# A change to a kernel

A Trainium2 kernel in raw Bass. Each change is traced through the code before it is run; then its result is given, and at the end why.

## The inputs

From the reference program:

~~~python
D_MODEL = 2048
BATCH = 1
SEQ = 256
DEPTH = 1
HEAD_DIM = 128
N_MIX_HEADS = D_MODEL // HEAD_DIM
A_HEADS = N_MIX_HEADS // 4
B_HEADS = (N_MIX_HEADS - A_HEADS) // 2
C_HEADS = N_MIX_HEADS - A_HEADS - B_HEADS
A_DK = HEAD_DIM
A_DV = HEAD_DIM
A_W = A_HEADS * A_DK
B_W = B_HEADS * HEAD_DIM
C_W = C_HEADS * HEAD_DIM
MIX_W = A_W + B_W + C_W
IN_SPLITS = [A_W, A_W, A_W, A_W, B_W, B_W, B_W, B_HEADS, C_W, C_W, C_W]
IN_COLS = sum(IN_SPLITS)
A_CHUNK = 64
B_Q_BLOCK = 128
C_BLOCK = 256
C_TOPK = 3
C_Q_BLOCK = 64
D_FF = 5632
CONV_W = 3
PLE_DIM = 256
EPS = 1e-6
TINY = 1e-30
NEG = -1e30
MIX_WIDTH = D_MODEL
BLOCK = 128
SWA_HEADS = 16
SWA_KV_HEADS = 2
SWA_HEAD_DIM = 64
SWA_GROUP = SWA_HEADS // SWA_KV_HEADS
WINDOW = 128
REL_BUCKETS = 32
REL_MAX_DIST = 128
MLA_HEADS = 8
MLA_Q_RANK = 384
MLA_KV_RANK = 128
MLA_NOPE_DIM = 128
MLA_ROPE_DIM = 64
MLA_V_DIM = 128
MLA_QK_DIM = MLA_NOPE_DIM + MLA_ROPE_DIM
ROPE_THETA = 10000.0
D_FF_2 = 4 * D_MODEL
OFF_SWA_Q = 0
def setup_inputs(seed=0):
    out = dict(first_inputs(seed))
    for name, value in second_inputs(seed + 1).items():
        if name != "x":
            out[name + "_2"] = value
    return out
def setup_inputs(seed=0):
    import zlib
    import numpy as np
    out = dict(_drawn_inputs(seed))
    spreads = {}
    factors = {'attn_norm': 3.946,
     'fox_bf': 4.395,
     'hgrn_onorm': 8.0,
     'fox_qnorm': 8.0,
     'fox_knorm': 8.0,
     'moba_qnorm': 8.0,
     'moba_knorm': 8.0,
     'ffn_norm': 4.233,
     'conv_b': 8.0,
     'ple_norm': 64.0,
     'b_mod_2': 5.096,
     'attn_norm_g_2': 8.0,
     'swa_sinks_2': 200.0,
     'rel_bias_2': 12.301,
     'mla_q_norm_g_2': 31.587,
     'mla_kv_norm_g_2': 38.469,
     'mlp_norm_g_2': 22.836,
     'final_norm_g_2': 21.845}
    for name, (base, spread) in spreads.items():
        noise = np.random.default_rng([zlib.crc32(name.encode()), seed]).standard_normal(out[name].shape)
        drawn = base * np.exp(spread * noise) if base else spread * noise
        out[name] = __import__('jax').numpy.asarray(drawn.astype(out[name].dtype))
    for name, factor in factors.items():
        out[name] = (out[name] * factor).astype(out[name].dtype)
    return out
~~~

## The kernel

This version passes the check below. Parts that the changes do not touch are left out, as marked.

~~~python
from contextlib import ExitStack
import numpy as np
import concourse.bass as bass
from concourse import mybir
F32 = mybir.dt.float32
F32R = mybir.dt.float32r
ACT = mybir.ActivationFunctionType
ALU = mybir.AluOpType
AX = mybir.AxisListType
P = 128
T = 256
DM = 2048
KB = DM // P
EPS = 1e-6
TINY = 1e-30
NEG = -1e30
HD = 128
A_H, B_H, C_H = 4, 6, 6
D_FF = 5632
D_FF2 = 8192
SWA_H, SWA_D, SWA_KV = 16, 64, 2
MLA_H, MLA_N, MLA_R = 8, 128, 64
MLA_QR, MLA_KVR = 384, 128
REL = 32
LVL = [1, 2, 4, 8, 16, 32, 64]
LN_SPLIT = 2.0 ** -40
SLOPES = [float(np.float32(2.0) ** np.float32(-8.0 * (i + 1) / C_H)) for i in range(C_H)]
CH = 8
NC1 = D_FF // (CH * P)
CH_LAST = D_FF // P - CH * NC1
NC2 = D_FF2 // (CH * P)
U_A, U_B, U_C = 16, 19, 18
U_OUT = 8
U_FFN1 = 3 * D_FF // P
# ... lines 35 to 40 stand in the diff
HS = 4
LOOK = 3
NMOD = 2 * 6 * KB
MOD_SLOTS = 2
COLS = {}
_n = 0
for _name, _k in (("attn", 16), ("ffn", 16), ("ple", 16), ("attn2", 16), ("mlp2", 16), ("final", 16),
                  ("fq", 1), ("fk", 1), ("mq", 1), ("mk", 1), ("onorm", 1), ("lb", 4),
                  ("qn", 3), ("kvn", 1), ("bf", 1), ("sink", 16), ("eps", 1), ("bmod", 96), ("conv", 4 * (D_FF // P))):
    COLS[_name] = (_n, _k)
    _n += _k
NPAR = _n
HROWS = 32 + 2 * B_H
def stages(*names):
    return {n: i + 1 for i, n in enumerate(names)}
class Counts:
    def __init__(self, eng, **start):
        self.eng, self.n, self.i, self.per = eng, dict(start), None, {}
    def val(self, name, value):
        step = self.per.get(name, 0)
        return value + self.i * step if step else value
    def loop(self, times, body, **per):
        before = dict(self.n)
        with self.eng.Fori(0, times) as i:
            self.i, self.per = i, per
            body()
        up = {k: self.n[k] - before[k] for k in self.n}
        assert all(up[k] == per.get(k, 0) for k in up), (up, per)
        self.i, self.per = None, {}
        for k in up:
            self.n[k] = before[k] + times * up[k]
H_EXP, H_REC, H_KEY, H_LNIN, H_LN, H_SCAN, H_SIGQ, H_SILUQ = 10, (12, 14), 16, 18, 19, 21, 24, 26
H_V, H_LV, H_STEP, H_GATE = 28, 28, 4, 38
H_END = H_LV + H_STEP * (len(LVL) + 1)
def timed(*events):
    return stages(*[n for _, n in sorted(events, key=lambda e: e[0])])
HA = timed((H_EXP, "exp_nf"), (H_EXP, "lb_exp"), (H_LN, "ln"), (H_SIGQ, "sig_q"), (H_V + 1, "vtok"),
           *[(H_LV + H_STEP * n + 1, f"exp{m}") for n, m in enumerate(LVL + [128])], (H_GATE, "sig_g"),
           (H_END, "at01"), (H_END + 1, "sq"), (H_END + 2, "rms"))
HV = timed((H_EXP, "lb_d"), (H_LNIN, "ln_in"), (H_SCAN, "w_free_q"), (H_SILUQ, "silu_q"),
           *[(H_LV + H_STEP * n + d, f"{w}{m}") for n, m in enumerate(LVL + [128]) for d, w in ((0, "dec"), (1, "kq"))],
           (H_GATE + 1, "silu_g"), (H_END + 2, "rstd"), (H_END + 3, "done"))
HP = timed((H_V, "vT"), *[(H_LV + H_STEP * n, f"lvl{m}") for n, m in enumerate([0] + LVL + [128])],
           (H_END + 1, "o"), (H_END + 2, "var"), (H_END + 3, "rstd"))
def build(nc, a):
    ctx = ExitStack()
    with ctx:
        base = [16512]
        def at(name, shape, off_kb, dt=F32):
            return nc.alloc_sbuf_tensor_at(name, shape, dt, offset=base[0] + int(off_kb * 1024))
        def sem(name):
            return ctx.enter_context(nc.semaphore(name))
        raw = at("raw", [P, RAW, 2048], 0)
        wh = at("wh", [P, HS, 1024], 32, F32R)
        wl = at("wl", [P, HS, 1024], 48, F32R)
        modraw = at("modraw", [P, MOD_SLOTS, 1024], 64)
        cb = at("cb", [P, 2048], 72)
        tbias = at("tbias", [P, SWA_H, T], 112)
# ... lines 99 to 110 left out
        lat = at("lat", [P, 28, T], 148)
# ... lines 112 to 173 left out
        rel_dram = nc.dram_tensor("rel_rows", [SWA_H, 384], F32, kind="Internal").ap()
        c_dram = nc.dram_tensor("c_silu", [KB, P], F32, kind="Internal").ap()
        s_raw = [sem(f"raw_loaded{i}") for i in range(RAW)]
        s_round, s_split, s_used, s_evac = map(sem, ("hi_rounded", "lo_ready", "half_used", "block_taken"))
# ... lines 178 to 216 left out
        for name, nu, nb in (("A", U_A, 16), ("B", U_B, 19), ("C", U_C, 18), ("out", U_OUT, 16), ("outb", U_OUT, 16),
                             ("ffn1", U_FFN1 - KB // 4, 2 * (D_FF // P) + KB * NC1), ("plep", U_PLEP, 8),
                             ("down1", KB // 4, KB), ("pleg", U_PLEG, 16),
                             ("in2", U_IN2, U_IN2), ("uq", U_UQ, 6), ("ukv", U_UKV, 8),
# ... lines 221 to 223 left out
            b0 += nb
# ... lines 225 to 239 left out
            if kind == "eight":
                return [(h, [(t, t) for t in range(8)], True, True)]
            if kind == "quad":
                return [(2 * h + b, [(4 * b + k, k) for k in range(4)], True, True) for b in range(2)]
            raise ValueError(kind)
        NBLK = {"full": 1, "eight": 2, "quad": 4}
        XPAIR = [xs[:, k, :, :] for k in range(KB)]
        XFFN = XPAIR[0:8] + [xc[:, k, :, :] for k in range(8)]
        XP = [px[:, k, :, :] for k in range(2)]
        XD = [xd[:, k, :, :] for k in range(KB)]
        XOF = {"attn": XPAIR, "ffn": XFFN, "ple": XPAIR, "attn2": XD, "mlp2": XD}
        XLAT = [xlat[:, k, :, :] for k in range(4)]
        XMIX = {"out": [xm[:, k, :, :] for k in range(KB // 2)] + XPAIR[8:16], "out2": XPAIR[8:16] + XPAIR[0:8]}
        SCALED = {"B": U_A, "C": U_A + U_B, "out": U_A + U_B + U_C,
                  "pleg": U_A + U_B + U_C + 2 * (D_FF // P)}
        SCALED["in2"] = SCALED["pleg"] + U_PLEG
        SCALED["ffn2"] = SCALED["in2"] + U_IN2
        hpairs = lambda buf, n=CH: [buf[:, j, :, :] for j in range(n)]
        FIRST_BLOCKS, ENTRY_SUMS = 4, {5: (0, 1), 6: (2,), 7: (3,)}
        MOD_UNIT = 5
        JOB_LAG = 3
        LEVELS = LVL + [128]
        FOX_V, FOX_J, MOBA_N = 8, 13, 2 * U_C - 8
        MOBA_V = {30: 0, 34: 1}
        MIX_AT = 29
        MOBA_J = 1
        REL_AT, VT_AT, LAT, SWA_EARLY, SWA_J = 24, 8, 19, 6, 8
        MLA_J = 2
        SQ_EIGHT, SQ_QUAD, SQ_PLE = 5, 3, 10
        SUM_EIGHT, SUM_QUAD, SUM_PLE = (9, 13), (7,), (14, 22, 30)
        def share(n, i, first, end):
            i, m = i - first, end - first
            return range(n * i // m, n * (i + 1) // m) if 0 <= i < m else ()
        normed_in = lambda u: share(KB, u, 3, 14)
        LATE_MODS = 18
        POOL_MODS = NMOD - LATE_MODS
        fox_steps = lambda i: share(B_H + JOB_LAG, i, FOX_J, MOBA_N)
        moba_steps = lambda i: share(C_H + JOB_LAG, i, MOBA_J, 2 * U_OUT - 1)
        SWA_STEP = [SWA_J + 2 * s if s < SWA_EARLY else LAT + 2 + s - SWA_EARLY for s in range(SWA_H + JOB_LAG)]
        swa_steps = lambda i: [s for s, at_half in enumerate(SWA_STEP) if at_half == i]
        mla_steps = lambda i: share(MLA_H + JOB_LAG, i, MLA_J, 2 * U_OUT - 1)
        out_taken = lambda steps, i: [j - JOB_LAG for j in steps(i) if j >= JOB_LAG]
        qt = lambda t: slice(t * P, (t + 1) * P)
        into = lambda j, n: strip[:, 2 * B_H - 1 - j:2 * B_H - 1 - j + n]
        into2 = lambda j: strip2[:, 2 * B_H - 1 - j:2 * B_H - 1 - j + HROWS]
        spread2 = lambda j: pick[:, j:j + 1].to_broadcast([HROWS, P])
        spread = lambda j, n: ident[0:n, j:j + 1].to_broadcast([n, P])
        part = lambda t: slice(P * t, P * (2 * t + 1))
        keys = lambda t: P * (t + 1)
        def fox_job(h):
            sel = ident[0:B_H, h:h + 1]
            return dict(scores=lambda t: [(sec[:, S0 + h, qt(t)], sec[:, S0 + B_H + h, 0:keys(t)]),
                                          (sel.to_broadcast([B_H, P]), fnp[:, 1, 0:keys(t)])],
                        bias=causal, scale=1.0, slope=None, sink=None, row=lambda t: fqt[:, B_H * t + h:B_H * t + h + 1],
                        v=[vt[:, q, h * P:(h + 1) * P] for q in range(2)], rows=slice(0, P), out=mix[:, A_H + h, :])
        def moba_job(h):
            return dict(scores=lambda t: [(sec[:, S1 + h, qt(t)], sec[:, S1 + C_H + h, 0:keys(t)])],
                        bias=dist, scale=None, slope=SLOPES[h], sink=None,
# ... lines 298 to 307 stand in the diff
            r = slice(SWA_D * (h % 2), SWA_D * (h % 2) + SWA_D)
            kv = h % SWA_KV
            return dict(scores=lambda t: [(sec2[r, SWA_Q[h // 2], qt(t)], sec2[r, SWA_K, 0:keys(t)])],
                        bias=tbias[:, h, ::-1], scale=SWA_D ** -0.5, slope=None, sink=col("sink", h),
                        v=[vt[:, 0, q * P + kv * SWA_D:q * P + (kv + 1) * SWA_D] for q in range(2)],
                        rows=r, out=mix[r, h // 2, :])
        def mla_job(h):
            r = slice(MLA_R * (h % 2), MLA_R * (h % 2) + MLA_R)
            return dict(scores=lambda t: [(lat[:, QN + h, qt(t)], lat[:, KN + h, 0:keys(t)]),
                                          (lat[r, QR + h // 2, qt(t)], sec2[r, KR, 0:keys(t)])],
                        bias=causal, scale=(MLA_N + MLA_R) ** -0.5, slope=None, sink=None,
                        v=[vt[:, q, h * P:(h + 1) * P] for q in range(2)], rows=slice(0, P), out=mix[:, 8 + h, :])
        @block.sync
        def _(sp):
            def load_x(g):
                sp.dma_start(x[:, 4 * g:4 * g + 4, :], a["x"][:, 4 * g:4 * g + 4, :]).then_inc(s_x[g], 16)
            sp.dma_start(par[:, :], a["par"]).then_inc(s_par, 16)
            load_x(0)
            sp.dma_start(raw[:, 0, 0:1024], a["w"][0, :, 0:1024]).then_inc(s_w0, 16)
            load_x(1)
            sp.dma_start(raw[:, 0, 1024:2048], a["w"][0, :, 1024:2048]).then_inc(s_raw[0], 16)
            sp.dma_start(raw[:, 1, 0:1024], a["w"][1, :, 0:1024]).then_inc(s_w2, 16)
            sp.dma_start(raw[:, 1, 1024:2048], a["w"][1, :, 1024:2048]).then_inc(s_raw[1], 16)
            load_x(2)
            load_x(3)
            for u in range(2, RAW):
                sp.dma_start(raw[:, u, :], a["w"][u, :, :]).then_inc(s_raw[u], 16)
            for dst, src in ((ident[:, :], a["ident"]), (dist[:, :], a["dist"]), (causal[:, :], a["causal"])):
                sp.dma_start(dst, src).then_inc(s_const, 16)
            sp.dma_start(hmask[:, :, :], a["hmask"]).then_inc(s_hm, 16)
            rounds, rest = divmod(UNITS - RAW, RAW)
            with sp.Fori(0, rounds) as i:
                for r in range(RAW):
                    sp.wait_ge(s_split, i * (2 * RAW) + 2 * r + 2)
                    sp.dma_start(raw[:, r:r + 1, :],
                                 a["w"][bass.ds(i * RAW + (RAW + r), 1), :, :].rearrange("a p n -> p a n")
                                 ).then_inc(s_raw[r], 16)
            for r in range(rest):
                u = RAW * (rounds + 1) + r
                sp.wait_ge(s_split, 2 * (u - RAW) + 2)
                sp.dma_start(raw[:, r, :], a["w"][u, :, :]).then_inc(s_raw[r], 16)
            for q in range(4):
                sp.wait_ge(s_fin, q + 1)
                sp.dma_start(a["out"][:, 4 * q:4 * q + 4, :], y[:, 4 * q:4 * q + 4, :]).then_inc(s_out, 16)
            sp.wait_ge(s_out, 64)
        @block.gpsimd
        def _(pool):
            pool.dma_start(crow[:, :], a["c"]).then_inc(s_c, 16)
            pool.wait_ge(s_raw[1], 16)
            for n in range(MOD_SLOTS):
                pool.dma_start(modraw[:, n, :], a["wmod"][n, :, :]).then_inc(s_modl[n], 16)
            pool.wait_ge(s_crow, 1)
            pool.dma_start(c_dram, crow[:, :]).then_inc(s_cw, 16)
            pool.wait_ge(s_cw, 16)
            pool.dma_start(cb[:, :], bass.AP(tensor=c_dram.tensor, offset=0, ap=[[0, P], [1, KB * P]])).then_inc(s_cb, 16)
            with pool.Fori(0, POOL_MODS // MOD_SLOTS - 1) as i:
                for n in range(MOD_SLOTS):
                    pool.wait_ge(s_modu, i * MOD_SLOTS + n + 1)
# ... lines 366 to 380 left out
            for g in range(4):
                src = bass.AP(tensor=rel_dram.tensor, offset=g * 4 * 384, ap=[[1, P], [384, 4], [1, T]])
                pool.dma_start(tbias[:, 4 * g:4 * g + 4, :], src).then_inc(s_rb, 16)
# ... lines 384 to 389 left out
        def _(pe):
            c = Counts(pe, h=0, b=0, hp=0)
            def unit(kind, src, xwait=None, between=None, joined=False):
                for half in range(2):
# ... lines 394 to 398 left out
                    for bi, tiles, first, last in gemm_blocks(kind, half):
                        if first and b + bi >= 4:
                            pe.wait_ge(s_evac, c.val("b", b + bi - 3))
                        out = PS[(b + bi) % 4]
                        for n, (t, k) in enumerate(tiles):
# ... lines 404 to 407 left out
                            xh, xl, pair = src[k][:, 0, :], src[k][:, 1, :], src[k].rearrange("p a t -> p (a t)")
# ... lines 409 to 426 left out
            def early_sums(n, i, at):
                if i in at:
                    square_sums(n, at.index(i))
# ... lines 430 to 603 left out
            def eights(name, src, between, n):
                for u in range(U_OUT):
                    unit("eight", src[0:8], XS[name] if u == 0 else None, lambda q: between(2 * u + q))
                for u in range(U_OUT):
                    unit("eight", src[8:16], XS[name] + 8 if u == 0 else None,
                         lambda q: early_sums(n, 2 * u + q, SUM_EIGHT))
            eights("mix", XMIX["out"], moba, N_FFN)
            def down(buf):
                c.n["hp"] += CH
                pe.wait_ge(s_h, c.val("hp", c.n["hp"]))
                for _ in range(KB // 2):
                    unit("eight", hpairs(buf))
            def ups(src, n=CH, name=None, late_sums=None, joined=False):
                for j in range(n):
                    unit("full", src, XS[name] if name and j == 0 else None, joined=joined)
# ... lines 619 to 623 left out
            for _ in range(NC1 - 1):
# ... lines 625 to 631 left out
            for _ in range(2 * U_PLEP):
                hh, b = c.n["h"], c.n["b"]
                pe.wait_ge(s_split, hh + 1)
                for q in range(2):
                    pe.wait_ge(s_evac, b + q - 3)
                    for r in range(2):
                        out = PS[(b + q) % 4][:, r * T:(r + 1) * T]
                        for k in range(2):
                            w = slice((4 * q + 2 * r + k) * P, (4 * q + 2 * r + k + 1) * P)
                            hi, lo = wh[:, hh % HS, w], wl[:, hh % HS, w]
                            nc.tensor.matmul(out, hi, XP[k][:, 0, :], start=k == 0, stop=False)
                            nc.tensor.matmul(out, hi, XP[k][:, 1, :], start=False, stop=False)
                            m = nc.tensor.matmul(out, lo, XP[k][:, 0, :], start=False, stop=k == 1)
                m.then_inc(s_used, 1)
                c.n["h"] += 1
                c.n["b"] += 2
            pe.wait_ge(s_h, CH * NC1 + CH_LAST)
            c.n["hp"] += CH_LAST
            for u in range(KB // 4):
                unit("quad", hpairs(hs, CH_LAST), between=lambda q: early_sums(N_PLE, 2 * u + q, SUM_QUAD), joined=True)
            def pleg(i):
                early_sums(N_ATTN2, i, SUM_PLE)
                if i == REL_AT:
                    pe.wait_ge(s_rl, 32)
                    nc.tensor.matmul(PS[5][0:SWA_H, 0:384], relb[:, :], oneh[:, :], start=True, stop=True).then_inc(s_rp, 1)
            for u in range(U_PLEG):
                unit("full", XPAIR, XS["ple"] if u == 0 else None, lambda q: pleg(2 * u + q))
                for g in ((1, 2), (3,))[u] if u < 2 else ():
                    square_sums(N_PLE, g)
            def swa(i):
                if i == 4:
                    square_sums(N_ATTN2, 3)
                if i == VT_AT:
                    pe.wait_ge(s_rr, 1)
                    pe.wait_ge(s_evac, FIRST["in2"][1] + SWA_V + 1)
                    for t in range(2):
                        m = nc.tensor.transpose(PS[7][:, qt(t)], sec2[:, SWA_V, qt(t)], ident[:, :])
                    m.then_inc(s_vT, 1)
                if i == LAT + 1:
                    pe.wait_ge(s_hsq, 13)
                    pe.wait_ge(s_oe, J_SWA + SWA_EARLY - JOB_LAG)
                    for k in range(3):
                        m = nc.tensor.matmul(PS[7][:, 0:T], ones[:, :], hsq4[:, k, :], start=k == 0, stop=k == 2)
                    m.then_inc(s_hss, 1)
                    nc.tensor.matmul(PS[7][:, T:2 * T], ones[:, :], hsq4[:, 3, :], start=True, stop=True).then_inc(s_hss, 1)
                for j in swa_steps(i):
                    if j == JOB_LAG:
                        pe.wait_ge(s_vt, 7)
                    if j == SWA_EARLY:
                        pe.wait_ge(s_hrms, 4)
                    if j % 2 == 0 and j < SWA_H:
                        pe.wait_ge(s_evac, FIRST["in2"][1] + SWA_Q[j // 2] + 1)
                    job_step(J_SWA, swa_job, SWA_H, j)
            pe.wait_ge(s_sh, 2)
            for u in range(U_IN2):
                unit("full", XD, XS["attn2"] if u == 0 else None, lambda q: swa(2 * u + q), True)
            pe.wait_ge(s_cl, 3)
            for n in range(2 * (U_UQ + U_UKV)):
                swa(2 * U_IN2 + n)
                r = n - ROPE_AT
                if 0 <= r < len(ROPE):
                    if r == 0:
                        pe.wait_ge(s_cs, 32)
                        pe.wait_ge(s_lg, J_MLA)
                    if r >= 2:
# ... lines 697 to 707 stand in the diff
                        out = PS[(b + q) % 4][:, r * T:(r + 1) * T]
                        for k, pair in enumerate(src):
                            t = (2 * q + r) * len(src) + k
                            hi, lo = wh[:, hh % HS, t * P:(t + 1) * P], wl[:, hh % HS, t * P:(t + 1) * P]
                            nc.tensor.matmul(out, hi, pair[:, 0, :], start=k == 0, stop=False)
                            nc.tensor.matmul(out, hi, pair[:, 1, :], start=False, stop=False)
                            m = nc.tensor.matmul(out, lo, pair[:, 0, :], start=False, stop=k == len(src) - 1)
                m.then_inc(s_used, 1)
                c.n["h"] += 1
                c.n["b"] += nb
            def mla(i):
                if i == 0:
                    pe.wait_ge(s_evac, FIRST["out2"][1])
                    pe.wait_ge(s_oe, J_MLA)
                if i < MLA_H // 2:
                    v_transposes(7, lat[:, VN:VN + MLA_H, :], i)
                for j in mla_steps(i):
                    if j == 0:
                        pe.wait_ge(s_kvr, len(ROPE))
                    job_step(J_MLA, mla_job, MLA_H, j)
            eights("mix2", XMIX["out2"], mla, N_MLP2)
            pe.wait_ge(s_sh, 4)
            ups(XD, name="mlp2", late_sums=N_MLP2, joined=True)
            ups(XD, joined=True)
            pe.wait_ge(s_xs, XS["mlp2n"] + KB)
            for _ in range(NC2 // 2 - 1):
                for q in range(2):
                    down(hs2[q])
                    ups(XPAIR)
            down(hs2[0])
            c.n["hp"] += CH
            pe.wait_ge(s_h, c.n["hp"])
            def token_sums(src, first, last):
                for t in range(2):
                    m = nc.tensor.matmul(PS[4 + t][:, 0:1], src[:, qt(t)], ones[:, 0:1], start=first, stop=last)
                m.then_inc(s_ssq, 1)
            def final_sums(i):
                if i in SUM_EIGHT:
                    g = SUM_EIGHT.index(i)
                    pe.wait_ge(s_sqs, 4 * N_FINAL + g + 1)
                    token_sums(sqs[:, g, :], g == 0, False)
            for u in range(KB // 2):
                unit("eight", hpairs(hs2[1]), between=lambda q: final_sums(2 * u + q))
            assert c.n["h"] == 2 * UNITS and c.n["b"] == FIRST["end"][1]
            pe.wait_ge(s_sqs, 4 * N_FINAL + 3)
            token_sums(sqs[:, 2, :], False, False)
            for k in range(4):
                pe.wait_ge(s_lsq, k + 1)
                token_sums(sq[:, 1, k, :], False, k == 3)
            pe.wait_ge(s_rcol, 1)
            for t in range(2):
                m = nc.tensor.matmul(PS[6][:, qt(t)], rcol[:, t:t + 1].to_broadcast([P, P]), ident[:, :], start=True, stop=True)
            m.then_inc(s_rrow, 1)
        @block.scalar
        def _(act):
            c = Counts(act, h=0, b=0, t=0, g=0, y=0, k=0)
            def rnd(h):
                if h < 2 * UNITS:
                    u = h // 2
                    if h == 0:
                        act.wait_ge(s_w0, 16)
                    elif h == 2:
                        act.wait_ge(s_w2, 16)
                    elif h in (1, 3):
                        act.wait_ge(s_raw[u], 16)
                    elif h % 2 == 0:
                        v = 16 * (u // RAW + 1)
                        act.wait_ge(s_raw[u % RAW], v + c.i * (c.per["h"] * 16 // (2 * RAW)) if c.per else v)
                    if h >= HS:
                        act.wait_ge(s_used, c.val("h", h - HS + 1))
                    nc.scalar.activation(wh[:, h % HS, :], raw[:, u % RAW, (h % 2) * 1024:(h % 2 + 1) * 1024],
                                         ACT.Copy).then_inc(s_round, 1)
            def step(after=None, between=None, first=None, late=None):
                for q in range(2):
                    if first and q == 0:
                        first()
                    rnd(c.n["h"] + LOOK)
                    c.n["h"] += 1
                    if after and q == 0:
                        after()
                    if late and q == 1:
                        late()
                    if between:
                        between(q)
            def half_copy(tmps):
                n = c.n["t"]
                act.wait_ge(s_used, c.val("h", c.n["h"]))
                slots = tmps.shape[1]
                if n >= slots:
                    act.wait_ge(s_scl, c.val("t", n - slots + 1))
                nc.scalar.activation(tmps[:, n % slots, :], PS[c.n["b"] % 4][:, T:2 * T], ACT.Copy).then_inc(s_hc, 1)
                c.n["t"] += 1
                c.n["b"] += 1
            low_half = lambda: half_copy(tk)
            low_half_a = lambda: half_copy(tk_a)
            def steps(n):
                for _ in range(n):
                    step()
            def latent_take(n):
                b, q = FIRST["uq"][1] + sum(LATENT_BANKS[:n]), LATENT_BANKS[n] - 1
                act.wait_ge(s_used, c.n["h"])
                act.wait_ge(s_evac, b)
                nc.scalar.activation(LATENT_DST[n][q], PS[(b + q) % 4][:, :], ACT.Copy).then_inc(s_evac, 1)
            def squares(n, g):
                if 4 * n + g >= 2:
                    act.wait_ge(s_sqs, 4 * n + g - 1)
                nc.scalar.activation(sq[:, g % 2, :, :], x[:, 4 * g:4 * g + 4, :], ACT.Square).then_inc(s_sq, 1)
            def early_squares(n, i, first, every, ready):
                g, r = divmod(i - first, every)
                if r == 0 and 0 <= g < 3:
                    ready(g)
                    squares(n, g)
            def root_table():
                nc.scalar.activation(small[:, 36:37], col("eps"), ACT.Sqrt)
            def root(n):
                act.wait_ge(s_ssq, 4 * n + 4)
                nc.scalar.activation(RSTD[n][:, 0:T], PS[4][:, 0:T], ACT.Sqrt, scale=1.0 / DM, bias=col("eps")).then_inc(s_rms, 1)
            def hi_x(name, ks):
                for k in ks:
                    nc.scalar.activation(XOF[name][k][:, 0, 0:T], x[:, k, :], ACT.Copy, scale=GAIN[name][:, k:k + 1]
                                         ).then_inc(s_yh, 1)
            def shift_hi(n, shift):
                act.wait_ge(s_mod, n + 1)
                nc.scalar.activation(xd[:, :, 0, T:T + 2], shift.unsqueeze(2).to_broadcast([P, KB, 2]), ACT.Copy
                                     ).then_inc(s_sh, 1)
            def hi_normed(ks):
                for k in ks:
                    act.wait_ge(s_yn, k + 1)
                    nc.scalar.activation(xs[:, k, 0, :], yn[:, k % 4, :], ACT.Identity, bias=SH2[:, k:k + 1]
                                         ).then_inc(s_yh, 1)
            def his(phase, dsts, srcs):
                act.wait_ge(s_used, 2 * FIRST[phase][0])
                for d, s in zip(dsts, srcs):
                    nc.scalar.activation(d[:, 0, :], s, ACT.Copy).then_inc(s_yh, 1)
            def add_bias(phase, j, dst, fn=ACT.Identity):
                act.wait_ge(s_scl, SCALED[phase] + j + 1)
                nc.scalar.activation(dst, tb[:, j % 2, 0:T], fn, bias=tb[:, j % 2, T:T + 1]).then_inc(s_evac, 1)
            def head_norm(m, s0, i):
                if 0 <= i < 3:
                    for j in (2 * i, 2 * i + 1):
                        if j >= 2:
                            act.wait_ge(s_hss, 6 * m + j - 1)
                        nc.scalar.activation(hsq[:, j % 2, :], sec[:, s0 + 2 * j:s0 + 2 * j + 2, :]
                                             .rearrange("p a t -> p (a t)"), ACT.Square).then_inc(s_hsq, 1)
                if i == 3:
                    act.wait_ge(s_hss, 6 * m + 6)
                    nc.scalar.activation(hrs[:, :], PS[6][0:HROWS, 0:T], ACT.Sqrt, scale=1.0 / HD,
                                         bias=col("eps")[0:HROWS, :]).then_inc(s_hrms, 1)
            def v_copy(n, g, bank=None):
                act.wait_ge(s_vT, n + g + 1)
                nc.scalar.activation(vt[:, :, 2 * g * P:(2 * g + 2) * P],
                                     PS[6 + g % 2 if bank is None else bank][:, :].rearrange("p (t c) -> p t c", t=2), ACT.Copy).then_inc(s_vt, 1)
            def job_step(j0, make, n, j):
                if 0 <= j - 3 < n:
                    d, J = make(j - 3), j0 + j - 3
                    act.wait_ge(s_pv, J + 1)
                    nc.scalar.activation(d["out"], PS[7][d["rows"], 0:T], ACT.Copy).then_inc(s_oe, 1)
                if 0 <= j - 2 < n:
                    J = j0 + j - 2
                    act.wait_ge(s_tr, J + 1)
                    if J >= 2:
                        act.wait_ge(s_pv, J - 1)
                    nc.scalar.activation(probT[:, J % 2, :], PS[6][:, 0:3 * P], ACT.Copy).then_inc(s_pt, 1)
# ... lines 871 to 995 left out
            def eights(phase, jobs_done, between, n, into_next, mixed, begin=None):
# ... lines 997 to 1000 left out
                def second(i):
                    if i:
                        act.wait_ge(s_evac, b + i)
                        hi_x(into_next, [i - 1])
                    early_squares(n, i, SQ_EIGHT, 4, lambda g: act.wait_ge(s_evac, b + 4 * g + 4))
# ... lines 1006 to 1010 left out
                act.wait_ge(s_evac, b + KB)
# ... lines 1012 to 1057 left out
            for _ in range(NC1 - 1):
# ... lines 1059 to 1066 left out
            def proj_take(n):
                act.wait_ge(s_used, c.n["h"])
                act.wait_ge(s_evac, FIRST["plep"][1] + 2 * n)
                for q in range(2):
                    nc.scalar.activation(mix[:, 4 * n + 2 * q:4 * n + 2 * q + 2, :].rearrange("p a t -> p (a t)"),
                                         PS[(FIRST["plep"][1] + 2 * n + q) % 4][:, :], ACT.Copy).then_inc(s_evac, 1)
# ... lines 1073 to 1082 left out
            def last_down(i):
                if i:
                    act.wait_ge(s_evac, b + 2 * i)
                    hi_x("ple", (2 * i - 2, 2 * i - 1))
                early_squares(N_PLE, i, SQ_QUAD, 2, lambda g: act.wait_ge(s_evac, b + 4 * g + 4))
            for u in range(KB // 4):
                step(between=lambda q: last_down(2 * u + q))
            act.wait_ge(s_evac, b + KB)
# ... lines 1091 to 1118 left out
            def swa(i):
# ... lines 1120 to 1129 left out
                for k in (0, 1, 2) if i == LAT + 5 else (3,) if i == LAT + 6 else ():
                    act.wait_ge(s_qk, 2 + k // 3)
                    nc.scalar.activation(XLAT[k][:, 0, :], sec2[:, CQ + k, :], ACT.Copy).then_inc(s_ch, 1)
# ... lines 1133 to 1138 left out
                if i == LAT - 1:
                    act.wait_ge(s_evac, FIRST["in2"][1] + CKV + 1)
# ... lines 1141 to 1144 left out
            for n in range(len(LATENT_BANKS)):
# ... lines 1146 to 1152 left out
            latent_take(len(LATENT_BANKS) - 1)
# ... lines 1154 to 1168 left out
            def relu2(n):
# ... lines 1170 to 1173 left out
                act.wait_ge(s_evac, FIRST["ffn2"][1] + n + 1)
# ... lines 1175 to 1186 left out
            for _ in range(NC2 // 2 - 2):
                ffn2_body(lambda: h_hi(hs2[1], CH - 1))
            downs2(lambda: h_hi(hs2[1], CH - 1))
            def weighted(k):
                act.wait_ge(s_evac, FIRST["end"][1] - KB + k + 1)
# ... lines 1192 to 1196 left out
            def final(i):
                if i:
                    weighted(i - 1)
                early_squares(N_FINAL, i, SQ_EIGHT, 4, lambda g: act.wait_ge(s_evac, FIRST["end"][1] - KB + 4 * g + 4))
# ... lines 1201 to 1210 left out
        def _(dve):
# ... lines 1212 to 1238 left out
            def take(dst):
                nc.vector.tensor_reduce(dst, bank()[:, :].rearrange("p (a t) -> p t a", a=2), AX.X, ALU.add
                                        ).then_inc(s_evac, 1)
            def take_scaled(dst, tmps, by):
# ... lines 1243 to 1245 left out
                nc.vector.tensor_tensor(tmp, bank()[:, 0:T], tmp, ALU.add).then_inc(s_evac, 1)
                dve.wait_ge(s_evac, c.val("b", c.n["b"]))
# ... lines 1248 to 1252 left out
            def add_joined(ks):
                for k in ks:
                    nc.vector.tensor_tensor(x[:, k, :], bank()[:, 0:T], x[:, k, :], ALU.add).then_inc(s_evac, 1)
                dve.wait_ge(s_evac, c.n["b"])
            def add_blocks(ks, gate=None):
                bs = [bank() for _ in ks]
                for q in range(2):
# ... lines 1260 to 1268 left out
                    else:
                        for i in ins:
                            i.then_inc(s_evac, 1)
# ... lines 1272 to 1312 left out
            def take_rstd(phase, j, by):
                if j >= 2:
                    dve.wait_ge(s_evac, FIRST[phase][1] + j - 1)
                nc.vector.tensor_tensor(tb[:, j % 2, :], bank()[:, 0:T + 2], by[:, :], ALU.mult).then_inc(s_scl, 1)
            def lo(ready, pair, src, shift=None):
                dve.wait_ge(s_yh, ready + 1)
                hi = pair[:, 0, :].bitcast(F32)
                if shift is None:
                    m = nc.vector.tensor_tensor(pair[:, 1, :], src, hi, ALU.subtract)
                else:
                    m = nc.vector.scalar_tensor_tensor(pair[:, 1, :], src, shift, hi, ALU.add, ALU.subtract)
# ... lines 1324 to 1422 left out
            def decays(k):
# ... lines 1424 to 1433 left out
                mask = hmask[:, 0 if prev == 0 else 1 + LVL.index(prev), :].unsqueeze(1).to_broadcast([P, A_H, P])
# ... lines 1435 to 1447 left out
            def hgrn(i):
# ... lines 1449 to 1458 left out
                if i in H_REC:
                    n = 2 * H_REC.index(i)
# ... lines 1461 to 1635 left out
            for _ in range(NC1 - 1):
# ... lines 1637 to 1646 left out
            dve.wait_ge(s_evac, FIRST["down1"][1])
# ... lines 1648 to 1701 left out
            def swa(i):
# ... lines 1703 to 1708 left out
                for k in range(2):
# ... lines 1710 to 1719 left out
                    if i == LAT + 6 + k:
                        for j in (3,) if k else range(3):
                            dve.wait_ge(s_ch, j + 1)
                            nc.vector.tensor_tensor(XLAT[j][:, 1, :], sec2[:, CQ + j, :], XLAT[j][:, 0, :].bitcast(F32),
# ... lines 1724 to 1736 left out
            def latent_take(n):
                if LATENT_BANKS[n] == 2:
                    b = FIRST["uq"][1] + sum(LATENT_BANKS[:n])
                    dve.wait_ge(s_evac, b)
                    nc.vector.tensor_copy(LATENT_DST[n][0], PS[b % 4][:, :]).then_inc(s_evac, 1)
# ... lines 1742 to 1752 left out
            for n in range(len(LATENT_BANKS)):
                half((lambda: latent_take(n - 1)) if n else None, after=lambda: (swa(2 * U_IN2 + n), rope(n - ROPE_AT)),
                     pre=lambda: swa_jobs(2 * U_IN2 + n))
                c.n["b"] += LATENT_BANKS[n]
            tail(lambda: latent_take(len(LATENT_BANKS) - 1))
# ... lines 1758 to 1766 left out
            dve.wait_ge(s_evac, FIRST["out2"][1])
            eights("out2", J_END, mla, mla_jobs, N_MLP2, "mlp2", G1, lambda: shift_lo(1, SH2))
            def relu2(j):
# ... lines 1770 to 1772 left out
                dve.wait_ge(s_evac, c.val("b", c.n["b"]))
# ... lines 1774 to 1806 left out
            for _ in range(NC2 // 2 - 2):
# ... lines 1808 to 1817 left out
                nc.vector.tensor_tensor(b, b, PS[6][:, 0:T].unsqueeze(1).to_broadcast([P, 4, T]), ALU.mult).then_inc(s_fin, 1)
_OUT = "out_0_dram"
def kernel(**inputs):
    import concourse.bacc as bacc
    from concourse.bass_utils import run_bass_kernel_spmd as run
    i = {k: np.asarray(v) for k, v in inputs.items()}
    f32 = np.float32
    def feature_major(m):
        return np.ascontiguousarray(m.T.reshape(-1, P, m.shape[0]).transpose(1, 0, 2))
    def tiles(m):
        k, n = m.shape
        return m.reshape(k // P, P, n // P, P).transpose(2, 1, 0, 3)
    w = np.zeros((UNITS, P, 2, 8, P), f32)
    at = [0]
    def put(t, per_half):
        b, _, k, _ = t.shape
        if per_half == 0:
            w[at[0]:at[0] + b] = t.reshape(b, P, 2, 8, P)
            at[0] += b
        else:
            t = t.reshape(b // (2 * per_half), 2, per_half, P, k, P).transpose(0, 3, 1, 2, 4, 5)
            n = t.shape[0]
            w[at[0]:at[0] + n, :, :, 0:per_half * k] = t.reshape(n, P, 2, per_half * k, P)
            at[0] += n
    def row_halves_apart(n):
        t = w[0:n].transpose(2, 0, 1, 3, 4).copy()
        w[0:n] = t.reshape(n, 2, P, 8, P).transpose(0, 2, 1, 3, 4)
    w_in = i["w_in"][0]
    a_w, b_w, c_w = A_H * HD, B_H * HD, C_H * HD
    o = 4 * a_w + 3 * b_w
    put(tiles(w_in[:, a_w:2 * a_w]), 0)
    row_halves_apart(A_H)
    put(tiles(w_in[:, 0:a_w]), 0)
    put(tiles(w_in[:, 2 * a_w:o]), 0)
    put(tiles(w_in[:, o:o + P]), 0)
    put(tiles(w_in[:, o + B_H:o + B_H + 3 * c_w]), 0)
    for k in (0, KB // 2):
        put(tiles(i["w_out"][0])[:, :, k:k + KB // 2, :], 1)
    gate, up, down = (i[k][0] for k in ("w_gate", "w_up", "w_down"))
    n = CH * P
    for c in range(NC1 + 1):
        put(tiles(gate[:, c * n:(c + 1) * n]), 0)
        if c:
            put(tiles(down[(c - 1) * n:c * n, :]), 1)
        put(tiles(up[:, c * n:(c + 1) * n]), 0)
    put(tiles(i["w_ple_proj"][0]), 4)
    put(tiles(down[NC1 * n:, :]), 2)
    put(tiles(i["w_ple_gate"][0]), 0)
    w2 = i["w_in_2"][0]
    q, kv = SWA_H * SWA_D, SWA_D
    kr = q + 2 * SWA_KV * kv + MLA_QR + MLA_KVR
    lat = q + 2 * SWA_KV * kv
    order = [g * (SWA_H // SWA_KV) + j for j in range(SWA_H // SWA_KV) for g in range(SWA_KV)]
    swa_cols = np.concatenate([np.arange(h * SWA_D, (h + 1) * SWA_D) for h in order])
    w2q = w2[:, swa_cols]
    put(tiles(np.concatenate([w2[:, q + SWA_KV * kv:lat], w2[:, q:q + SWA_KV * kv], w2q[:, 0:3 * P], w2[:, lat:kr],
                              w2q[:, 3 * P:q], w2[:, kr:], w2[:, kr:]], axis=1)), 0)
    uq = i["w_uq_2"][0].reshape(MLA_QR, MLA_H, MLA_N + MLA_R)
# ... lines 1876 to 1881 stand in the diff
    ff1, ff2 = i["w_ff1_2"][0], i["w_ff2_2"][0]
    for c in range(NC2 + 2):
        if c >= 2:
            put(tiles(ff2[(c - 2) * n:(c - 1) * n, :]), 1)
        if c < NC2:
            put(tiles(ff1[:, c * n:(c + 1) * n]), 0)
    assert at[0] == UNITS
    par = np.zeros((P, NPAR), f32)
    def param(name, v):
        o, k = COLS[name]
        par[:, o:o + k] = v.reshape(k, P).T
    for name, key in (("attn", "attn_norm"), ("ffn", "ffn_norm"), ("ple", "ple_norm"), ("attn2", "attn_norm_g_2"),
                      ("mlp2", "mlp_norm_g_2"), ("final", "final_norm_g_2"), ("fq", "fox_qnorm"), ("fk", "fox_knorm"),
                      ("mq", "moba_qnorm"), ("mk", "moba_knorm"), ("onorm", "hgrn_onorm"), ("lb", "lb_logits"),
                      ("qn", "mla_q_norm_g_2"), ("kvn", "mla_kv_norm_g_2"), ("bmod", "b_mod_2")):
        param(name, i[key])
    par[0:B_H, COLS["bf"][0]] = i["fox_bf"][0]
    par[:, COLS["eps"][0]] = EPS
    par[:, COLS["sink"][0]:COLS["sink"][0] + SWA_H] = i["swa_sinks_2"].reshape(-1)[order]
    taps = np.concatenate([i["conv_w"][0], i["conv_b"]], axis=0).reshape(4, -1, P)
    par[:, COLS["conv"][0]:] = taps.transpose(2, 1, 0).reshape(P, -1)
    p_, j_ = np.arange(P)[:, None], np.arange(T)[None, :]
    seen = j_ <= P + p_
    dist = np.where(seen, -(P + p_ - j_), -1e33).astype(f32)
    causal = np.where(seen, 0.0, NEG).astype(f32)
    s_, t_ = np.arange(P)[:, None], np.arange(P)[None, :]
    hmask = np.stack([s_ == t_] + [(s_ // (2 * m) == t_ // (2 * m)) & (s_ // m % 2 == 0) & (t_ // m % 2 == 1)
                                   for m in LVL], axis=1).astype(f32)
    d = 2 * P - 1 - np.arange(3 * P)
    ok = (d >= 0) & (d < P)
    nf = np.maximum(d, 1).astype(f32)
    far = REL // 2 + (np.log(nf / f32(REL // 2)) / f32(np.log(P / (REL // 2))) * f32(REL // 2)).astype(np.int32)
    bucket = np.where(ok, np.where(d < REL // 2, d, np.minimum(far, REL - 1)), REL)
    oneh = (np.arange(REL + 1)[:, None] == bucket[None, :]).astype(f32)
    rel = np.concatenate([i["rel_bias_2"][:, order], np.full((1, SWA_H), NEG, f32)], axis=0)
    half = MLA_R // 2
    freq = f32(10000.0) ** (-np.arange(half, dtype=f32) / f32(half))
    ang = (np.arange(T, dtype=f32)[None, :] * freq[:, None])[np.arange(P) % half]
    sign = np.where(np.arange(P) % MLA_R < half, -1.0, 1.0).astype(f32)[:, None]
    cossin = np.stack([np.cos(ang), sign * np.sin(ang)], axis=1).astype(f32)
    swap = np.where(np.arange(P) % MLA_R < half, np.arange(P) + half, np.arange(P) - half)
    perm = (np.arange(P)[:, None] == swap[None, :]).astype(f32)
    arrays = {
        "w": w.reshape(UNITS, P, 2048),
        "wmod": np.ascontiguousarray(i["w_mod_2"][0].T).reshape(6 * KB, P, 2, 1024).transpose(0, 2, 1, 3).reshape(NMOD, P, 1024),
        "x": feature_major(i["x"][0]), "p": feature_major(i["p"][0, 0]),
        "c": i["c_2"].reshape(KB, P),
        "par": par, "ident": np.eye(P, dtype=f32), "dist": dist, "causal": causal, "hmask": hmask,
        "rel": rel, "oneh": np.concatenate([oneh[:, 382::-1], oneh[:, 383:]], axis=1), "cossin": cossin, "perm": perm,
    }
    nc = bacc.Bacc("TRN2", target_bir_lowering=False, num_devices=1)
    aps = {}
    for name, v in arrays.items():
        arrays[name] = v = np.ascontiguousarray(v)
        aps[name] = nc.dram_tensor(f"in_{name}", v.shape, mybir.dt.from_np(v.dtype), kind="ExternalInput").ap()
    aps["out"] = nc.dram_tensor(_OUT, (P, KB, T), F32, kind="ExternalOutput").ap()
    build(nc, aps)
    r = run(nc, [{f"in_{k}": v for k, v in arrays.items()}], core_ids=[0])
    got = r.results[0][_OUT]
    return got.transpose(2, 1, 0).reshape(1, T, DM)
~~~

## The check

Each version is built for the chip and then run in the instruction-level simulator with its race detector on. The run must end, and the outputs must be finite and agree with the reference within bounds. A version can fail by a data race, a semaphore race, a deadlock, NaN or inf, wrong values, a read of memory that it has not written, or a refusal by the build. The simulator fills memory that was never written with NaN and refuses most reads of bytes that still belong to an earlier tile.

## Change 1, to the kernel above

~~~diff
--- before.py
+++ after.py
@@ -35,6 +35,7 @@
 U_PLEP, U_PLEG = 2, 16
 U_IN2 = 15
 U_UQ, U_UKV = 3, 2
+KEY_HALVES = (0, 0, 1, 0, 1, 0, 1, 0, 1, 0)
 U_FFN2 = 2 * D_FF2 // P
 UNITS = U_A + U_B + U_C + 2 * U_OUT + U_FFN1 + U_PLEP + U_PLEG + U_IN2 + U_UQ + U_UKV + 2 * U_OUT + U_FFN2
 RAW = 4
@@ -298,10 +299,11 @@
                         v=[vt[:, q, h * P:(h + 1) * P] for q in range(2)], rows=slice(0, P), out=mix[:, A_H + B_H + h, :])
         SWA_V, SWA_K, SWA_Q, CQ, CKV, KR = 0, 1, (2, 3, 4, 9, 10, 11, 12, 13), 5, 8, 14
         QN, QR, KN, VN = 0, 8, 12, 20
-        LATENT_BANKS = [1] * (2 * U_UQ) + [2] * (2 * U_UKV)
-        _dst = [lat[:, o + q:o + q + 2, :].rearrange("p a t -> p (a t)")
-                for o, n in ((QR, 4), (QN, 8), (VN, 8), (KN, 8)) for q in range(0, n, 2)]
-        LATENT_DST = [_dst[sum(LATENT_BANKS[:n]):sum(LATENT_BANKS[:n + 1])] for n in range(len(LATENT_BANKS))]
+        LATENT_BANKS = [2 if key else 1 for key in KEY_HALVES]
+        FIRST_KEY = KEY_HALVES.index(1)
+        _dst = [iter([lat[:, o + q:o + q + 2, :].rearrange("p a t -> p (a t)") for o, n in parts for q in range(0, n, 2)])
+                for parts in (((QR, 4), (QN, 8)), ((VN, 8), (KN, 8)))]
+        LATENT_DST = [[next(_dst[key]) for _ in range(1 + key)] for key in KEY_HALVES]
         ROPE = [sec2[:, KR, :]] + [lat[:, QR + q, :] for q in range(4)]
         ROPE_AT = 2
         def swa_job(h):
@@ -697,11 +699,11 @@
                         pe.wait_ge(s_kvr, r - 1)
                     pe.wait_ge(s_evac, FIRST["uq"][1] + (r + 1) // 2)
                     nc.tensor.matmul(PS[4 + r % 2][:, 0:T], perm[:, :], ROPE[r], start=True, stop=True).then_inc(s_pm, 1)
-                if n == 2 * U_UQ:
+                if n == FIRST_KEY:
                     pe.wait_ge(s_cl, 4)
                 hh, b, nb = c.n["h"], c.n["b"], LATENT_BANKS[n]
                 pe.wait_ge(s_split, hh + 1)
-                src = XLAT[0:3] if n < 2 * U_UQ else XLAT[3:4]
+                src = XLAT[3:4] if KEY_HALVES[n] else XLAT[0:3]
                 for q in range(nb):
                     pe.wait_ge(s_evac, b - 3 if nb == 1 else b - 2)
                     for r in range(2):
@@ -1876,6 +1878,11 @@
     put(tiles(np.concatenate([uq[:, :, MLA_N:].reshape(MLA_QR, -1), uq[:, :, :MLA_N].reshape(MLA_QR, -1)], axis=1)), 2)
     ukv = i["w_ukv_2"][0].reshape(MLA_KVR, MLA_H, MLA_N + HD)
     put(tiles(np.concatenate([ukv[:, :, MLA_N:].reshape(MLA_KVR, -1), ukv[:, :, :MLA_N].reshape(MLA_KVR, -1)], axis=1)), 4)
+    first = at[0] - U_UQ - U_UKV
+    halves = w[first:at[0]].transpose(0, 2, 1, 3, 4).reshape(-1, P, 8, P).copy()
+    turn = [iter(range(0, 2 * U_UQ)), iter(range(2 * U_UQ, 2 * (U_UQ + U_UKV)))]
+    for h, key in enumerate(KEY_HALVES):
+        w[first + h // 2, :, h % 2] = halves[next(turn[key])]
     w_out2 = np.concatenate([i["w_out_2"][0][swa_cols], i["w_out_2"][0][q:]], axis=0)
     for k in (0, KB // 2):
         put(tiles(w_out2)[:, :, k:k + KB // 2, :], 1)
~~~

### Trace

**Step 1. The diff, hunk by hunk.**
- Hunk 1: `KEY_HALVES` is added, with six zeros and four ones. It fixes the order of the ten latent halves.
- Hunk 2: `LATENT_BANKS` and `LATENT_DST` follow that order, and `FIRST_KEY` is 2. These touch the PSUM bank counter `b`, `s_evac` targets and the `lat` slots.
- Hunk 3: the PE waits for `s_cl` 4 at n == 2, and `src` is chosen by `KEY_HALVES[n]`.
- Hunk 4: the host permutes the ten halves of `w` for the uq and ukv units.

**Step 2. Do the host weights match the new order?** `w[first:at[0]]` is (5, P, 2, 8, P). Transposed and flattened it gives ten halves of (P, 8, P), each unit's half 0 before its half 1. Iterator 0 gives 0..5 and iterator 1 gives 6..9. The writes `w[first + h // 2, :, h % 2]` take a (P, 8, P) slab, and `.copy()` keeps the source intact. Key halves receive ukv halves, and the others receive uq halves. On the PE, t = (2q + r)·len(src) + k reaches 5 for a query half (six tiles put per half) and 7 for a key half (eight tiles). The weights agree.

**Step 3. Are the destinations right?** `_dst[0]` holds QR pairs (2) then QN pairs (4), six in all, and six query halves take one each. `_dst[1]` holds VN (4) then KN (4), and four key halves take two each. Nothing is exhausted or left over. Halves 0 and 1 still write QR, so `ROPE` keeps its meaning. The lists are built eagerly inside `iter([...])`, so `parts` is not captured late.

**Step 4. Bank numbering.** `LATENT_BANKS` = [1,1,2,1,2,1,2,1,2,1], sum 14, equal to the printed 6 for uq plus 8 for ukv, so `FIRST["out2"]` is unchanged. With F = `FIRST["uq"][1]`, the blocks relative to F are: half 0: 0; half 1: 1; half 2: 2,3; half 3: 4; half 4: 5,6; half 5: 7; half 6: 8,9; half 7: 10; half 8: 11,12; half 9: 13.

**Step 5. Rope waits.** The PE waits `s_evac` ≥ F + (r+1)//2, which is at most F+2. Blocks 0 and 1 are single-bank halves, each taken by ACT after `act.wait_ge(s_evac, b)`. Values F+1 and F+2 therefore still mean QR's two blocks, and this place is sound.

**Step 6. Is XLAT[3] ready at half 2?** The PE waits `s_cl` 3 before the loop and 4 at n == 2, the first half that reads `XLAT[3]`. The DVE's subtraction for j = 3 is under `i == LAT + 6 + k` with k = 1, that is i = 26. Half 0 has i = 30, so the producer does not sit behind the new wait. The lines that increment `s_cl` are left out, but no cycle shows.

**Step 7. Who raises `s_evac` for a two-bank half?** On ACT, `latent_take` has q = 1: it waits `s_evac` ≥ b, copies bank (b+1)%4 and increments. On DVE, it waits `s_evac` ≥ b, copies bank b%4 and increments. Both wait for the same value b, and neither waits for the other. The Trainium skill's architecture overview says that engines run in parallel and synchronize only through semaphores. So b+1 may be reached by either increment, and only b+2 means both. After the ten halves, the unambiguous relative values are 1, 2, 4, 5, 7, 8, 10, 11, 13 and 14. Values 3, 6, 9 and 12 are ambiguous.

**Step 8. Does the PE wait on an ambiguous value?** The line is `pe.wait_ge(s_evac, b - 3 if nb == 1 else b - 2)`, unchanged.
- Half 2, b = 2: target 0. Sound.
- Half 3, b = 4: target 1, and block 0 held that bank. Sound.
- Half 4, b = 5: target 3. This is ambiguous.
- Half 5, b = 7: target 4. Sound.
- Half 6, b = 8: target 6. Ambiguous.
- Half 7, b = 10: target 7. Sound.
- Half 8, b = 11: target 9. Ambiguous.
- Half 9, b = 13: target 10. Sound.

In the old order, two-bank halves began at b = 6, 8, 10 and 12, so the targets were 4, 6, 8 and 10. The pairs completed at 8, 10, 12 and 14, hence every target was a boundary. Inserting single-bank halves between the pairs moves the targets into the middle of a pair.

**Step 9. What does the ambiguous value guard?** Half 4 writes blocks 5 and 6. Block 6 shares its bank with block 2, which the DVE copies. If ACT finishes block 3 first, `s_evac` reaches F+3 and the PE passes while the DVE may still be reading block 2. The matmul for block 6 would then start in that same bank. The PSUM page of the Trainium skill treats such an overlap of a matmul write and a VectorE read as a collision. Halves 6 and 8 repeat it: block 9 against DVE's block 5, block 12 against DVE's block 8.

**Step 10. Does another wait on the PE close this at half 4?** Rope step r = 2 waits `s_kvr` ≥ 1 and `s_evac` ≥ F+1, neither of which names block 2's take. For i = 34, `swa_steps` is empty: the last step, s = 18, lands at 21 + 12 = 33. There remains `pe.wait_ge(s_split, hh + 1)`. The DVE raises `s_split`, and `latent_take(2)` runs inside its `half` for n = 3. Whether half 4's split comes before or after that take depends on the body of `half`, which is left out. ACT rounds `LOOK` = 3 halves ahead, which leaves room for an early split. No printed line orders the two increments before the wait.

**Step 11. Other places.** ACT and DVE waits at take n use b, always a boundary. The next phase's wait at `FIRST["out2"][1]` is F+14, also a boundary. VN slots are now written from half 2 on, while SWA jobs run until n = 3. Overlaps of `lat` with other buffers lie in left-out allocations, and no fault is claimed there.

**Step 12. Weighing.** Weights, destinations and totals hold. The fault is the PE's wait at F+3 in half 4, repeated at F+6 and F+9: two unordered increments, from ACT and DVE, can each satisfy it. The ambiguity of the wait comes first, and the bank overlap is its possible consequence on some schedules. The expected failure is a semaphore race on `s_evac`, with a data race as the alternative report. A pass would need the hidden `s_split` order to cover it.

Verdict before the run: it fails with a semaphore race (chance of passing: 10 in 100).

### Result

The version failed with a semaphore race.

~~~text
SemaphoreRace: PE (I-9733) waits for semaphore $107 block_taken >= 311, which can be met by Activation (I-18064) (incremented it to 311) and also by DVE (I-23431) (incremented it to 312): on hardware the wait may pass after either.
~~~

## Trying a fix

Steps 8 and 9 found this. `FIRST["uq"][1]` is 308, so 311 is half 4's target, `b - 2` with b = 313; Activation (311) and DVE (312) take half 2's pair. The target needs a half's boundary: 312, then 315 and 318 for halves 6 and 8.

~~~diff
--- before.py
+++ after.py
@@ -706,5 +706,5 @@
                 src = XLAT[3:4] if KEY_HALVES[n] else XLAT[0:3]
                 for q in range(nb):
-                    pe.wait_ge(s_evac, b - 3 if nb == 1 else b - 2)
+                    pe.wait_ge(s_evac, b - 3 if nb == 1 else b - LATENT_BANKS[n - 1])
                     for r in range(2):
                         out = PS[(b + q) % 4][:, r * T:(r + 1) * T]
~~~

Targets for halves 2, 4, 6 and 8 become 309, 312, 315 and 318, all boundaries where both engines have finished every counted take; later takes wait for those boundaries. Each target covers the reused banks and asks only for takes through half n - 2, as the later pairs did before, so a deadlock is unlikely. The remaining risk is in left-out allocations: VN is now written earlier, and the first fault may have hidden an overlap there. Chance of passing: 85 in 100.

The patched version passed the check.

The run confirms that the boundary targets 312, 315 and 318 remove the race on `s_evac` and bring no deadlock; the patched version was not run on a chip. The patch cures the fault and keeps the interleaved order. It asks for slightly more than the banks need: halves 4, 6 and 8 wait for both takes of the pair before, of which only DVE's is in a bank that they reuse (their second), and half 2 waits for 309 where 308 covered its banks.

## Why change 1 failed

Between two increments of two different engines that wait for the same value and not for each other, a count names neither; only the end of the pair names both. The rule follows from `latent_take`, where ACT and DVE both wait for `b`. Before the change the two-bank halves came last, so `b - 2` always fell on the end of a complete take.

On a chip, passing on ACT's increment could let the matmul for block 314 enter the bank that DVE still reads, which the Trainium skill's PSUM page calls a collision. The report shows that `s_split`, which PE waits for first, does not order it; harm on a chip was not run.

The trace in hindsight. The forecast was right. Steps 7 and 8 decided it.

Step 2 is false where it says "7 for a key half (eight tiles)". With nb = 2 and len(src) = 1, t reaches 3, and `put(..., 4)` with one k tile gives four tiles. The agreement of weights still holds.

The result settles the doubt over whether the checker sees an order on `s_evac`. It also settles step 10's `s_split` question: PE waits for `s_split` before this wait, and DVE's increment to 312 is still unordered with it. The bank overlap of step 9 was not reported. The patched version excludes it, as its waits ask for both takes of the earlier pair. Its pass also means that the earlier writes to VN, left open in step 11, brought no reported fault.

To carry over. When a change reorders work of which some items are retired by two engines on one shared counter, recompute every wait on that counter and check that no target falls between two unordered increments, unless an earlier wait of the same engine already covers both.
